# A change to a kernel

A Trainium2 kernel in Tile. Each change is traced through the code before it is run; then its result is given, and at the end why.

## The inputs

From the reference program:

~~~python
D_MODEL = 1024
BATCH = 1
SEQ = 512
DEPTH = 1
GRID_W = 64
CTX_LEN = 256
EPS = 1e-6
MLA_HEADS = 8
MLA_NOPE = 64
MLA_ROPE = 32
MLA_V_HEAD = 64
MLA_Q_LORA = 384
MLA_KV_LORA = 256
MLA_WIDTH = MLA_HEADS * MLA_V_HEAD
MLA_SCALE = (MLA_NOPE + MLA_ROPE) ** -0.5
ROPE_AXIS_DIM = MLA_ROPE // 2
ROPE_THETA = 10000.0
Q_BLOCK = 128
GLA_HEADS = 4
GLA_HEAD_K = 128
GLA_HEAD_V = 128
GLA_KEY = GLA_HEADS * GLA_HEAD_K
GLA_VALUE = GLA_HEADS * GLA_HEAD_V
GLA_QSCALE = GLA_HEAD_K ** -0.5
GATE_RANK = 16
GATE_NORM = 16.0
GLA_CHUNK = 64
D_FF = 2816
CONV_W = 3
IN_SPLITS = (MLA_Q_LORA, MLA_KV_LORA, MLA_ROPE, GLA_KEY, GLA_KEY, GLA_VALUE, GLA_VALUE, 2 * GATE_RANK, 2 * D_MODEL)
IN_COLS = sum(IN_SPLITS)
kernel_name = "hybrid_mla_gla_convglu_dit"
_drawn_inputs = setup_inputs
def setup_inputs(seed: int = 0) -> dict:
    key = jax.random.key(seed)
    ks = jax.random.split(key, 24)
    f32 = jnp.float32
    def normal(k, shape, s=1.0):
        return s * jax.random.normal(k, shape, f32)
    def dense(k, shape, fan_in, gain=1.0):
        return normal(k, shape, gain * fan_in ** -0.5)
    def norm_gain(k, shape):
        return 1.0 + normal(k, shape, 0.05)
    return {
        "x": normal(ks[0], (BATCH, SEQ, D_MODEL)),
        "c": normal(ks[1], (BATCH, D_MODEL)),
        "ctx": normal(ks[2], (BATCH, CTX_LEN, D_MODEL)),
        "c_ctx": normal(ks[3], (D_MODEL,)),
        "w_ada": dense(ks[4], (DEPTH, D_MODEL, 6 * D_MODEL), D_MODEL, 0.5),
        "b_ada": normal(ks[5], (DEPTH, 6 * D_MODEL), 0.01),
        "norm1_g": norm_gain(ks[6], (DEPTH, D_MODEL)),
        "w_in": dense(ks[7], (DEPTH, D_MODEL, IN_COLS), D_MODEL),
        "q_norm_g": norm_gain(ks[8], (DEPTH, MLA_Q_LORA)),
        "w_uq": dense(ks[9], (DEPTH, MLA_Q_LORA, MLA_HEADS * (MLA_NOPE + MLA_ROPE)), MLA_Q_LORA),
        "kv_norm_g": norm_gain(ks[10], (DEPTH, MLA_KV_LORA)),
        "w_ukv": dense(ks[11], (DEPTH, MLA_KV_LORA, MLA_HEADS * (MLA_NOPE + MLA_V_HEAD)), MLA_KV_LORA),
        "gla_w_decay": dense(ks[12], (DEPTH, 2, GATE_RANK, GLA_KEY), GATE_RANK),
        "gla_b_decay": normal(ks[13], (DEPTH, 2, GLA_KEY), 0.1),
        "gla_norm_g": norm_gain(ks[14], (DEPTH, GLA_HEAD_V)),
        "w_br_mla": dense(ks[15], (DEPTH, MLA_WIDTH, D_MODEL), MLA_WIDTH),
        "w_br_gla": dense(ks[16], (DEPTH, GLA_VALUE, D_MODEL), GLA_VALUE),
        "w_out": dense(ks[17], (DEPTH, D_MODEL, D_MODEL), D_MODEL),
        "norm2_g": norm_gain(ks[18], (DEPTH, D_MODEL)),
        "w_up": dense(ks[19], (DEPTH, D_MODEL, 2 * D_FF), D_MODEL),
        "conv_w": dense(ks[20], (DEPTH, CONV_W, CONV_W, D_FF), CONV_W * CONV_W),
        "conv_b": normal(ks[21], (DEPTH, D_FF), 0.01),
        "w_down": dense(ks[22], (DEPTH, D_FF, D_MODEL), D_FF),
        "final_g": norm_gain(ks[23], (D_MODEL,)),
    }
def setup_inputs(seed=0):
    import zlib
    import numpy as np
    out = dict(_drawn_inputs(seed))
    spreads = {}
    factors = {'ctx': 3.775,
     'c_ctx': 3.183,
     'b_ada': 5.415,
     'norm1_g': 4.866,
     'q_norm_g': 8.0,
     'w_uq': 4.111,
     'kv_norm_g': 8.0,
     'gla_w_decay': 3.211,
     'gla_b_decay': 8.0,
     'gla_norm_g': 8.0,
     'norm2_g': 3.533,
     'conv_b': 43.178}
    for name, (base, spread) in spreads.items():
        noise = np.random.default_rng([zlib.crc32(name.encode()), seed]).standard_normal(out[name].shape)
        drawn = base * np.exp(spread * noise) if base else spread * noise
        out[name] = jnp.asarray(drawn.astype(out[name].dtype))
    for name, factor in factors.items():
        out[name] = (out[name] * factor).astype(out[name].dtype)
    return out
~~~

## The kernel

This version passes the check below. Parts that the changes do not touch are left out, as marked.

~~~python
from contextlib import ExitStack
import numpy as np
import concourse.bass as bass
import concourse.tile as tile
from concourse import mybir
from concourse._compat import with_exitstack
F32 = mybir.dt.float32
F32R = mybir.dt.float32r
I32 = mybir.dt.int32
AF = mybir.ActivationFunctionType
ALU = mybir.AluOpType
AX = mybir.AxisListType
T = 512
C = 256
D = 1024
KT = 8
# ... lines 17 to 23 left out
ATT_SCALE = 96.0 ** -0.5
GQ_SCALE = 128.0 ** -0.5
CQ, CKV, CKR, CGQ, CGK, CGV, CGR, CLOW, CGA, CGB = (
    0, 384, 640, 672, 1184, 1696, 2208, 2720, 2752, 3776)
ROWS = [("c", 8), ("c_ctx", 8), ("norm1_g", 8), ("b_ada", 48), ("q_norm_g", 3), ("kv_norm_g", 2),
        ("gla_norm_g", 1), ("gla_b_decay", 8), ("norm2_g", 8), ("conv_b", 22)]
ROW0 = {}
_r = 0
for _n, _k in ROWS:
# ... lines 33 to 39 stand in the diff
    ident = np.eye(128, dtype=np.float32)
    twice_diag = np.ones((128, 128), np.float32) + ident
    below = ((i[:, None] % 64) < i[None, :64]).astype(np.float32)
    sel = np.zeros((128, 4), np.float32)
    for n in range(4):
        sel[n::32, n] = 1.0
    t = np.arange(T)
    inv = (np.float32(10000.0) ** (-np.arange(0, 16, 2, dtype=np.float32) / np.float32(16))).astype(np.float32)
    ar = (t // 64).astype(np.float32)[:, None] * inv
    ac = (t % 64).astype(np.float32)[:, None] * inv
    cos = np.concatenate([np.cos(ar), np.cos(ar), np.cos(ac), np.cos(ac)], 1).astype(np.float32)
    sin = np.concatenate([-np.sin(ar), np.sin(ar), -np.sin(ac), np.sin(ac)], 1).astype(np.float32)
    qt = np.zeros((128, T), np.float32)
    qt[0:64] = ATT_SCALE
    qt[64:96] = cos.T * np.float32(ATT_SCALE)
    qt[96:128] = -sin.T * np.float32(ATT_SCALE)
    kt = np.concatenate([cos.T, cos.T, -sin.T, sin.T], 0).astype(np.float32)
    return np.ascontiguousarray(
        np.concatenate([ident, sel, twice_diag, below, qt, kt], 1).astype(np.float32))
NCONST = 128 * 2 + 64 + 4
@with_exitstack
def block_kernel(ctx: ExitStack, tc: tile.TileContext, p, out):
    nc = tc.nc
    pinned, behind = set(), {}
    class Engine:
        def __init__(self, name, eng):
            self.name, self.eng = name, eng
        def __getattr__(self, op):
            fn = getattr(self.eng, op)
# ... lines 69 to 75 left out
    V, A, G, PE, SY = (Engine("V", nc.vector), Engine("A", nc.scalar), Engine("G", nc.gpsimd),
                       Engine("PE", nc.tensor), Engine("SY", nc.sync))
    cnt = [0]
    def tl(pool, shape, dt, tag, bufs=None):
        cnt[0] += 1
        kw = {} if bufs is None else {"bufs": bufs}
        return pool.tile(shape, dt, name=f"{tag}_{cnt[0]}", tag=tag, **kw)
    cpool = ctx.enter_context(tc.tile_pool(name="cpool", bufs=1))
    small = ctx.enter_context(tc.tile_pool(name="small", bufs=2))
    s4 = ctx.enter_context(tc.tile_pool(name="s4", bufs=30))
    st = ctx.enter_context(tc.tile_pool(name="st", bufs=4))
    psp = ctx.enter_context(tc.tile_pool(name="psp", bufs=4, space=bass.MemoryType.PSUM))
# ... lines 88 to 92 left out
    def S4(shape, dt=F32R):
        return tl(s4, shape, dt, "s4")
    def S4f():
        return S4([128, 1024], F32)
    def sm(n, tag, bufs=2):
        return tl(small, [128, n], F32, tag, bufs)
    def raw_tile():
        return tl(st, [128, 1024], F32, "raw", 3)
# ... lines 101 to 104 left out
    def tt(eng, out_, a, b, op):
        return eng.tensor_tensor(out=out_, in0=a, in1=b, op=op)
    def sub(eng, out_, a, b):
        return eng.tensor_tensor(out=out_, in0=a, in1=b, op=ALU.subtract)
    def split(hi, lo, src, eng=None):
        A.copy(hi, src)
        return sub(eng or G, lo, src, f(hi))
    def mm3(o, sh, sl, mh, ml, first, last):
        PE.matmul(o, lhsT=sh, rhs=mh, start=first, stop=False)
        PE.matmul(o, lhsT=sh, rhs=ml, start=False, stop=False)
        return PE.matmul(o, lhsT=sl, rhs=mh, start=False, stop=last)
    def mm(o, a, b, first=True, last=True):
        PE.matmul(o, lhsT=a, rhs=b, start=first, stop=last)
    def k3(t_, k, n):
        return t_[:, 0:k * n].rearrange("p (k n) -> p k n", k=k)
    def grp(ap, a):
        return ap.rearrange("p (a b) -> p a b", a=a)
# ... lines 122 to 125 left out
    def rstd(ss, n, inv_n):
        v, r, t = sm(n, f"rv{n}"), sm(n, f"rr{n}"), sm(n, f"rt{n}")
        V.tensor_scalar(out=v, in0=ss, scalar1=inv_n, scalar2=EPS, op0=ALU.mult, op1=ALU.add)
        V.tensor_scalar(out=r.bitcast(I32), in0=v.bitcast(I32), scalar1=-0.5, scalar2=1597463007.0,
                        op0=ALU.mult, op1=ALU.add)
        V.tensor_scalar(out=v, in0=v, scalar1=-0.5, scalar2=None, op0=ALU.mult)
        for _ in range(3):
# ... lines 133 to 140 left out
    def rstd_exp(ss, n, inv_n, v=None):
        r, t = sm(n, f"rr{n}"), sm(n, f"rt{n}")
        if v is None:
            v = sm(n, f"rv{n}")
            V.tensor_scalar(out=v, in0=ss, scalar1=-0.5 * inv_n, scalar2=-0.5 * EPS, op0=ALU.mult, op1=ALU.add)
        A.activation(r, v, AF.Ln, scale=-2.0)
        A.activation(r, r, AF.Exp, scale=-0.5)
        if n == 1:
            V.tensor_scalar(out=t, in0=r, scalar1=r, scalar2=v, op0=ALU.mult, op1=ALU.mult)
            V.tensor_scalar(out=r, in0=t, scalar1=1.5, scalar2=r, op0=ALU.add, op1=ALU.mult)
        else:
            tt(V, t, r, r, ALU.mult)
            tt(V, t, t, v, ALU.mult)
            V.scalar_tensor_tensor(out=r, in0=t, scalar=1.5, in1=r, op0=ALU.add, op1=ALU.mult)
# ... lines 155 to 161 stand in the diff
    def load_cols(w, c0, n=128, k0=0, k1=KT):
        r = raw_tile()
        load[0] = SY.dma_start(out=k3(r, k1 - k0, n), in_=w[:, k0:k1, c0:c0 + n])
        return r
    def split_w(r, n=1024, eng=None):
        h, l = whl()
        split(h[:, 0:n], l[:, 0:n], r[:, 0:n], eng)
        return h, l
    cst = tl(cpool, [128, NCONST], F32, "cst")
    pcol = tl(cpool, [128, 128], F32, "pcol")
    cwT = tl(cpool, [128, 198], F32, "cwT")
    ident = cst[:, 0:128]
    sel = cst[:, 128:132]
    twice_diag = cst[:, 132:260]
    below = cst[:, 260:324]
    ones = tl(cpool, [128, 1], F32, "ones")
    V.memset(ones, 1.0)
    one_r = tl(cpool, [128, 1], F32R, "one_r")
    V.memset(f(one_r), 1.0)
    csilu = tl(cpool, [128, KT], F32, "csilu")
    modsh2 = tl(cpool, [128, 8], F32, "modsh2")
    modsc2 = tl(cpool, [128, 8], F32, "modsc2")
    b1sc = tl(cpool, [128, 8], F32, "b1sc")
    b2sc = tl(cpool, [128, 8], F32, "b2sc")
    def cols(name, j, n):
# ... lines 187 to 196 stand in the diff
                    V.tensor_scalar(out=acc, in0=r3[:, k, :], scalar1=c_, scalar2=None, op0=ALU.mult)
                else:
# ... lines 199 to 207 stand in the diff
            if k == 0:
                V.tensor_scalar(out=acc, in0=r_[0][:, 0, :], scalar1=c_, scalar2=None, op0=ALU.mult)
            else:
                V.scalar_tensor_tensor(out=acc, in0=r_[k // 4][:, k % 4, :], scalar=c_, in1=acc, op0=ALU.mult,
                                       op1=ALU.add)
    def mod_small(acc, dst, add_cols, mul_cols):
        ps = pb()
        for i in range(2):
            mm(ps[:, i:i + 1], acc[:, i * 128:(i + 1) * 128], ones[:, 0:1])
        tt(V, dst, ps[:, 0:2], add_cols, ALU.add)
        if mul_cols is not None:
            tt(V, dst, dst, mul_cols, ALU.mult)
    def mod_fin(j, acc):
        j2 = 2 * (j % 4)
        if j < 4:
            mod_small(acc, modsh2[:, j2:j2 + 2], cols("b_ada", 24 + j2, 2), None)
        else:
            mod_small(acc, modsc2[:, j2:j2 + 2], b2sc[:, j2:j2 + 2], cols("norm2_g", j2, 2))
    def mp_tile():
        return sm(256, "mp", 2)
    def total(ps, hi, lo):
        for x in (hi, lo):
            mm(ps, one_r.broadcast_to([128, 128]), x, x is hi, x is lo)
    def mod_bcast(acc, dst):
        ps = pb()
        mm(ps[:, 0:256], ones.broadcast_to([128, 128]), acc)
        tt(V, dst, dst, ps[:, 0:256], ALU.add)
    begun, ended = [], [0]
    def mod_begin(tile_, acc=None):
        begun.append(mod_part(3072 + len(begun) * 256, mp_tile() if acc is None else acc, tile_))
# ... lines 238 to 241 left out
    hTh = [S4([128, 2, 512]) for _ in range(4)]
    hTl = [S4([128, 2, 512]) for _ in range(4)]
    cTh, cTl = [], []
    def lat(kt, a=0, n=512):
        return hTh[kt // 2][:, kt % 2, a:a + n], hTl[kt // 2][:, kt % 2, a:a + n]
    def cxt(kt, a=0, n=256):
        return cTh[kt // 4][:, kt % 4, a:a + n], cTl[kt // 4][:, kt % 4, a:a + n]
    def tok(kt, t):
        return lat(kt, t * 128, 128) if t < 4 else cxt(kt, (t - 4) * 128, 128)
    def proj(w, ps, tokens=lat, n=512):
        wh, wl = k3(w[0], 8, 128), k3(w[1], 8, 128)
        for k in range(KT):
# ... lines 254 to 256 left out
    LF = S4([128, 1024])
    lfs = LF[:, 0:768]
    wst = S4([128, 1024])
    oT = [None] * 4
    masks = S4f()
    cstat2, filler = masks[:, 0:512], masks[:, 512:1024]
    cstat = [grp(cstat2[:, 256 * i:256 * i + 256], KT) for i in range(2)]
    with tc.tile_pool(name="e1", bufs=1) as e1:
        def EK(n=768, dt=F32):
            return tl(e1, [128, n], dt, "kT", 4)
# ... lines 267 to 296 stand in the diff
            SY.dma_start(out=xs[t], in_=src)
        def load_wq(k):
            wq_raw.append(EK())
            SY.dma_start(out=wq_raw[k], in_=w_uq[:, k, :])
        def load_wkv(k):
            wkv_raw.append(raw_tile())
            SY.dma_start(out=wkv_raw[k], in_=w_ukv[:, k, :])
        kvw = [[S4([128, 4, 256]) for _ in range(2)] for _ in range(2)]
        wpair = []
        def split_latents(j, parts=(0, 1)):
            r = wraw[j]
# ... lines 308 to 311 left out
            for i in parts:
                (h_, l_), w = both[i]
                if len(parts) == 1 and i == 1:
                    V.tensor_copy(h_, w)
                    sub(G, l_, w, f(h_))
# ... lines 317 to 319 left out
        def split_wq(k):
            r3 = grp(wq_raw[k], 8)
            h_, l_ = whl()
            h3, l3 = grp(h_, 8), grp(l_, 8)
            for (a, b, c) in ((0, 96, 0), (96, 128, 64)):
                A.copy(h3[:, :, a:b], r3[:, :, c:c + b - a])
                sub(V, l3[:, :, a:b], r3[:, :, c:c + b - a], f(h3[:, :, a:b]))
# ... lines 327 to 329 left out
        def split_wkv(s, k):
            if k == 0:
                wkv[s] = (S4([128, 1024]), S4([128, 1024])) if s else whl()
            r4 = wkv_raw[k].rearrange("p (h s d) -> p h s d", h=8, s=2)[:, :, s, :]
            hv, lv = [grp(w[:, k * 512:(k + 1) * 512], 8) for w in wkv[s]]
            A.copy(hv, r4)
            sub(G, lv, r4, f(hv))
        def load_misc():
            src = k3(raw_tile(), 8, 128)
            SY.dma_start(out=src[:, :, 0:32], in_=w_in[:, :, CKR:CKR + 32])
            for x in range(2):
                SY.dma_start(out=src[:, :, 64 + 32 * x:80 + 32 * x], in_=w_in[:, :, CLOW + 16 * x:CLOW + 16 * x + 16])
            return src
        def split_misc(src):
            mh, ml_ = S4([128, 8, 128]), S4([128, 8, 128])
            sw_i = src[:, :, 0:32].rearrange("p k (a s d) -> p k a s d", a=2, s=2)
            sw_o = src[:, :, 32:64].rearrange("p k (a s d) -> p k a s d", a=2, s=2)
            lo_o = src[:, :, 64:128].rearrange("p k (x u d) -> p k x u d", x=2, u=2)
# ... lines 348 to 350 left out
            split(mh, ml_, src, V)
            return mh, ml_
        mr = []
        def misc_copy():
            mr.append(S4f())
            for d in range(2):
                A.copy(mr[0][64 * d:64 * d + 32, 0:512], mps[0][64 + 32 * d:96 + 32 * d, :])
        def misc_parts():
            for d in range(2):
                rw = slice(64 * d, 64 * d + 32)
                G.tensor_copy(lfs[rw, 0:512], mr[0][rw, 0:512])
                sub(G, lfs[64 * d + 32:64 * d + 64, 0:512], mr[0][rw, 0:512], f(lfs[rw, 0:512]))
        def decay_weights():
            r, wd2 = S4f(), S4([128, 2, 512])
            for d in range(2):
                SY.dma_start(out=r[64 * d:64 * d + 16, 0:512], in_=p["gla_w_decay"][0, d])
            for d in range(2):
                yield
                rw = slice(64 * d, 64 * d + 16)
                G.tensor_copy(wd2[rw, 0, :], r[rw, 0:512])
                yield
                sub(G, wd2[rw, 1, :], r[rw, 0:512], f(wd2[rw, 0, :]))
                for n in range(3):
                    SY.dma_start(out=f(wst)[64 * d + 16 * n:64 * d + 16 * n + 16, 512 * d:512 * d + 512],
                                 in_=f(wd2)[rw, n % 2, :])
        junk = tl(e1, [128, 1024], mybir.dt.bfloat16, "ph", 2)
        def squared(t0):
            ss = sm(2, "ssx2")
            for t in range(2):
                A.activation(junk, xs[t0 + t], AF.Square, accum_out=ss[:, t:t + 1])
            return ss
        def normalised(t, a, b):
            V.tensor_scalar(out=xs[t][:, a:b], in0=xs[t][:, a:b], scalar1=rx[t // 2][:, t % 2:t % 2 + 1], scalar2=None,
                            op0=ALU.mult)
        rx = [None, None, None]
        shc, scc = tl(small, [128, 8, 2], F32, "shc", 1), tl(small, [128, 8, 2], F32, "scc", 1)
        two, single = [p2(), p2()], [pb() for _ in range(4)]
        accK, accQ, accR, mp = *two, single[0], single[3]
        kb_ = [accK[:, 0:512], accK[:, 512:1024]]
# ... lines 390 to 397 stand in the diff
                        mm(mp[32 * g:32 * g + 32, 0:128], cstat[i][:, kt, :], ada[j][i][:, kt, :], (i, rnd) == (0, 0),
                           (i, rnd) == (1, 1))
# ... lines 400 to 407 stand in the diff
        tps = [0]
        def columns(j, ctx_, t0, n):
            tps[0] += not ctx_
            tp = (mp if j < 6 else single[2])[:, j % 2 * 256:j % 2 * 256 + 256] if ctx_ else single[1 + tps[0] % 2]
            for t in range(n):
                PE.transpose(tp[:, t * 128:(t + 1) * 128], xs[4 * ctx_ + t0 + t][:, j * 128:(j + 1) * 128], ident)
# ... lines 414 to 421 stand in the diff
        def kv_w(j, k):
            return [kvw[j // 4][i][:, j % 4, k * 128:(k + 1) * 128] for i in range(2)]
        def kv_latents(j, a, b):
            h_, l_ = lat(j, a, b - a)
            for k in range(2):
                mm3(kb_[k][:, a:b], *kv_w(j, k), h_, l_, j == 0 and a == 0, j == 7)
        def q_latents(j, a, b, k0=0, k1=3):
            h_, l_ = lat(j, a, b - a)
            for k in range(k0, k1):
                ws = slice(k * 128, (k + 1) * 128)
                mm3(qb_[k][:, a:b], wj[j][0][:, ws], wj[j][1][:, ws], h_, l_, j == 0 and a == 0, j == 7)
        def fill(ps, n, width=256):
# ... lines 434 to 457 stand in the diff
        V.reciprocal(sc_, se)
        tt(V, csilu, cc[:, 0:8], sc_[:, 0:8], ALU.mult)
# ... lines 460 to 485 stand in the diff
            normalised(t, 0, 256)
        for t in (1, 2):
            normalised(t, 256, 1024)
        tp = columns(0, 0, 2, 2)
        modulated(0, 0, 2, 2, tp)
        rows = modulation(1)
        tp = columns(1, 0, 0, 4)
        kv_latents(0, 256, 512)
        factors(1, rows)
        normalised(3, 256, 1024)
        split_latents(1)
        modulated(1, 0, 0, 4, tp)
        q_latents(0, 256, 512)
        load_ada(2)
        load_w(2)
        load_ada(3)
# ... lines 502 to 511 stand in the diff
                load_ada(5)
                load_w(5)
                load_x(4)
                load_x(5)
                SY.dma_start(out=cst[:, 132:NCONST], in_=p["consts"][:, 132:NCONST])
            elif j == 3:
                load_ada(6)
                load_w(6)
                load_ada(7)
                load_w(7)
            elif j == 4:
                for k in range(2):
                    load_wq(k)
                SY.dma_start(out=qtab, in_=p["consts"][:, NCONST:NCONST + 512])
                SY.dma_start(out=kcos[0:64, :], in_=p["consts"][0:64, NCONST + 512:NCONST + 1024])
                SY.dma_start(out=ksin[0:64, :], in_=p["consts"][64:128, NCONST + 512:NCONST + 1024])
# ... lines 528 to 531 left out
        def context(a, b):
            tp = [columns(kt, 1, 0, 2) for kt in range(a, b)]
            for kt in range(a, b):
                modulated(kt, 1, 0, 2, tp[kt - a])
        mraw_, ssc = [], sm(2, "ssx2")
        for j in range(1, 8):
            n = j + 1
            if n < 8:
                tp = columns(n, 0, 0, 4)
                rows = modulation(n)
            if j in (5, 6):
                for t in (4, 5):
# ... lines 544 to 557 stand in the diff
                factors(n, rows)
                q_latents(j, 0, 512, 0, 2)
                modulated(n, 0, 0, 4, tp)
                if j >= 5:
                    context(2 * j - 10, 2 * j - 8)
                q_latents(j, 0, 512, 2, 3)
            extra_loads(j)
            if j in (3, 4):
                A.activation(junk, xs[j + 1], AF.Square, accum_out=ssc[:, j - 3:j - 2])
            if j == 3:
                for _ in range(2):
                    cTh.append(S4([128, 4, 256]))
                    cTl.append(S4([128, 4, 256]))
            elif j == 4:
                rx[2] = rstd_exp(ssc, 2, 1.0 / D)
            elif j == 6:
                split_wq(0)
        pinned.discard("SY")
        def spread(ps, r_, n):
            for t in range(n):
                mm(ps[:, t * 128:(t + 1) * 128], r_[:, t:t + 1].broadcast_to([128, 128]), ident)
        def totals(ss, sq, n):
            for t in range(n):
                for i, s_ in enumerate(sq):
                    mm(ss[:, t:t + 1], s_[:, t * 128:(t + 1) * 128], ones[:, 0:1], i == 0, i == len(sq) - 1)
        def scaled(v, ss, width):
            V.tensor_scalar(out=v, in0=ss, scalar1=-0.5 / width, scalar2=-0.5 * EPS, op0=ALU.mult, op1=ALU.add)
        kvLh, kvLl, kvC = S4([128, 2, 512]), S4([128, 2, 512]), S4([128, 4, 256])
        def kvl(k, t=None):
            if t is None:
# ... lines 588 to 593 left out
        def misc(i, k0=0, k1=KT):
            tokens, n = ((lat, 512), (cxt, 256))[i]
            for k in range(k0, k1):
                h_, l_ = tokens(k)
                mm3(mps[i], mwh[:, k, :], mwl[:, k, :], h_, l_, k == 0, k == 7)
        def misc_out(i):
            n = (512, 256)[i]
            for d in range(2):
                src = mps[i][64 + 32 * d:96 + 32 * d, :]
                hi = lfs[64 * d:64 * d + 32, 512 * i:512 * i + n]
                A.copy(hi, src)
                sub(V, lfs[64 * d + 32:64 * d + 64, 512 * i:512 * i + n], src, f(hi))
        VV = [S4([128, 1024]) for _ in range(6)]
# ... lines 607 to 613 left out
        def q_table(qp):
            X = tl(e1, [128, 512], F32, "X", 1)
            tt(V, X, qp, qtab, ALU.mult)
            return X
        def q_parts(h, X):
            q2 = S4([128, 2, 512])
            A.copy(q2[:, 0, :], X)
            sub(G if h else V, q2[:, 1, :], X, f(q2[:, 0, :]))
# ... lines 622 to 649 left out
        def scores(h, n):
# ... lines 651 to 655 left out
            mx, rs = sm(1, "mx", 4), sm(1, "rs", 4)
            V.tensor_reduce(out=mx, in_=sp[:, 0:768], op=ALU.max, axis=AX.X, negate=True)
            pt = EP() if n < 2 else raw_tile()[:, 0:768]
            P[h].append(pt)
            open_.append((pt, rs, sp, mx))
        def exped():
            for pt, rs, sp, mx in open_:
                A.activation(pt, sp[:, 0:768], AF.Exp, bias=mx, accum_out=rs)
            exped_.extend(open_)
            open_.clear()
        def normed(n=4):
            for pt, rs, sp, mx in exped_[:n]:
                V.reciprocal(rs, rs)
                G.tensor_scalar(out=pt, in0=pt, scalar1=rs, scalar2=1.0, op0=ALU.mult, op1=ALU.mult)
            del exped_[:n]
        def heads_out(h, po):
            i, pr = h % 2, h // 2
            if i == 0:
                oT[pr] = S4([128, 2, 512])
# ... lines 675 to 679 left out
        def turned(h, s):
            half, kk = divmod(s, 3)
            tp = single[s % 2]
            for m in range(2):
                for n in range(2):
                    PE.transpose(tp[:, m * 256 + n * 128:m * 256 + (n + 1) * 128],
                                 P[h][2 * half + n][:, (2 * kk + m) * 128:(2 * kk + m + 1) * 128], ident)
# ... lines 687 to 690 left out
        def weighed(h, s, po, x2_):
            half, kk = divmod(s, 3)
            vs = slice(h * 128, (h + 1) * 128)
            for m in range(2):
                kt = 2 * kk + m
# ... lines 696 to 709 left out
        def gla_v(t, k0=0, k1=KT):
# ... lines 711 to 774 left out
        vq = sm(6, "rv6")
        def q_latent(k):
            g_ = col("q_norm_g", k)
            A.activation(qch[k], qb_[k], AF.Copy, scale=g_)
# ... lines 779 to 784 left out
        sk, sq = [EK() for _ in range(2)], []
        for k in range(2):
            A.activation(sk[k][:, 0:512], kb_[k], AF.Square)
# ... lines 788 to 792 left out
        sq.append(EK())
        A.activation(sq[0][:, 0:512], qb_[0], AF.Square)
# ... lines 795 to 798 left out
        for k in (1, 2):
            sq.append(EK())
            A.activation(sq[k][:, 0:512], qb_[k], AF.Square)
# ... lines 802 to 805 left out
        for k in range(2):
            V.scalar_tensor_tensor(out=kn[k][:, 0:512], in0=kb_[k], scalar=col("kv_norm_g", k), in1=rb[:, 0:512],
                                   op0=ALU.mult, op1=ALU.mult)
            if k == 0:
                sc = EK()
                A.activation(sc[:, 0:512], single[1], AF.Square)
# ... lines 812 to 825 left out
        spread(single[0], rq[:, 0:4], 4)
# ... lines 827 to 835 left out
        for k in range(2):
            V.scalar_tensor_tensor(out=kc[:, 256 * k:256 * k + 256], in0=cb_[k], scalar=col("kv_norm_g", k),
                                   in1=rb[:, 0:256], op0=ALU.mult, op1=ALU.mult)
        A.copy(kvC[:, 0:2, :], kc[:, 0:512].rearrange("p (k n) -> p k n", k=2))
        tt(V, qtab, qtab, single[0], ALU.mult)
# ... lines 841 to 846 left out
        kTh, kTl = [EK(768, F32R), EK(768, F32R)], [EK(768, F32R), EK(768, F32R)]
        A.copy(kTh[0][64:128, :], rot[0:64, :])
        sub(V, kTl[0][64:128, :], rot[0:64, :], f(kTh[0][64:128, :]))
        values(0, single[0])
        key_parts(0)
        q_mm(1, single[1])
        misc_out(1)
        key_parts(1)
        values_out(0, single[0])
        misc_copy()
        X1 = q_table(single[1])
        scores(0, 0)
        q_parts(1, X1)
        values(1, single[3])
        scores(0, 1)
        values(2, single[1])
# ... lines 863 to 866 left out
        values_out(1, single[3])
        scores(0, 2)
        normed()
        values_out(2, single[1])
# ... lines 871 to 873 left out
        values(3, single[2])
        step = turned(0, 0)
        exped()
        values_out(3, single[2])
        normed()
        pinned.discard("G")
        pend = None
        for h in range(NH):
            po = single[2 + h % 2]
# ... lines 883 to 891 left out
    def sigmoid(dst, ps):
        A.activation(dst, ps, AF.Exp, scale=-1.0)
        A.activation(dst, dst, AF.Ln, bias=1.0)
        return A.activation(dst, dst, AF.Exp, scale=-1.0)
    yT = [None] * GH
    m1 = [None] * 4
    gt1 = S4([128, 1024], F32)
    G.dma_start(out=gt1, in_=p["b_ada"][0:1, 2048:3072].broadcast_to([128, 1024]))
    gate_ = ctx.enter_context(tc.tile_pool(name="gate", bufs=1))
    gt2 = tl(gate_, [128, 1024], F32, "gt2")
    G.memset(gt2, 0.0)
    SY.dma_start(out=gt2[0:1, :], in_=p["b_ada"][0:1, 5120:6144])
# ... lines 904 to 911 stand in the diff
    with tc.tile_pool(name="egl", bufs=1) as eg:
        smask = LF[:, 768:1024].bitcast(mybir.dt.bfloat16)
        pinned.add("G")
        G.memset(smask, 1.0)
        G.memset(grp(smask, 4)[:, :, 0:1], 0.0)
        pinned.discard("G")
        one_c = ones[:, 0:1].broadcast_to([128, 256])
        def E2(tag, n, bufs):
# ... lines 920 to 923 left out
        def proj_kq(h):
            wk = split_w(load_cols(w_in, CGK + h * 128))
# ... lines 926 to 930 left out
            wq = split_w(load_cols(w_in, CGQ + h * 128))
# ... lines 932 to 934 left out
            A.activation(gq, qp, AF.Copy, scale=GQ_SCALE)
            return gk, gq
        def decay(h):
            zp, zc = p2(), [pb(), pb()]
            T1, T2, C1, C2 = E2("T1", 512, 2), E2("T2", 512, 2), E2("C1", 256, 1), E2("C2", 256, 1)
            for d in range(2):
                wd = wst[:, d * 512 + h * 128:d * 512 + (h + 1) * 128]
                mm(zp[:, d * 512:(d + 1) * 512], wd, lfs[:, 0:512])
                mm(zc[d][:, 0:256], wd, lfs[:, 512:768])
            z2 = (zp[:, 0:512], zp[:, 512:1024])
            c2 = (zc[0][:, 0:256], zc[1][:, 0:256])
            for t1, t2, z in ((T1, T2, z2), (C1, C2, c2)):
                for d in range(2):
                    bd = col("gla_b_decay", 4 * d + h)
                    A.activation(t1[:, d, :], z[d], AF.Abs, bias=bd)
                    V.tensor_scalar(out=t2[:, d, :], in0=z[d], scalar1=bd, scalar2=0.0, op0=ALU.add, op1=ALU.min)
                A.activation(t1, t1, AF.Exp, scale=-1.0)
                A.activation(t1, t1, AF.Ln, bias=1.0)
# ... lines 953 to 958 left out
            for d, (mi, la, tot) in enumerate(((63, 127, 255), (64, 0, 0))):
                B4 = grp(T1[:, d, :], 4)
                V.tensor_copy(ml[:, 0, 4 * d:4 * d + 4], B4[:, :, mi])
                V.tensor_copy(ml[:, 1, 4 * d:4 * d + 4], B4[:, :, la])
                sub(V, grp(T2[:, d, :], 4), B4, B4[:, :, mi:mi + 1].broadcast_to([128, 4, 128]))
# ... lines 964 to 966 left out
            A.activation(ml, ml, AF.Exp, scale=1.0 / 16)
            A.activation(T1, T2, AF.Exp, scale=1.0 / 16)
            A.activation(T2, T2, AF.Exp, scale=-1.0 / 16)
            A.activation(C1, C2, AF.Exp, scale=1.0 / 16)
# ... lines 971 to 973 left out
        def apply(kq, dec):
            gk, gq = kq
            T1, T2, C1, C2, ml = dec
            Qp, Qi = S4([128, 2, 512], F32), S4([128, 2, 512], F32)
            tt(G, C1, rep(gk[:, 512:768], 2), C1, ALU.mult)
# ... lines 979 to 985 left out
        def to_tokens(dec, Q):
            T1, T2, C1, C2, ml = dec
            Qp, Qi = Q
            tp, tc_ = p2(), pb()
            for d in range(2):
                for t in range(2):
                    PE.transpose(tc_[:, d * 256 + t * 128:d * 256 + (t + 1) * 128], C1[:, d, t * 128:(t + 1) * 128], ident)
            V.tensor_copy(C2, grp(tc_, 2))
            for d in range(2):
                for t in ORDER[d][:3]:
                    PE.transpose(tp[:, d * 512 + t * 128:d * 512 + (t + 1) * 128], Qi[:, d, t * 128:(t + 1) * 128], ident)
            A.copy(T1[:, 0, 0:384], tp[:, 0:384])
            A.copy(T1[:, 1, 128:512], tp[:, 640:1024])
            tt(V, g8(Qi), g8(Qp), each(ml[:, 0, :], 128), ALU.mult)
        def states(h, dec):
# ... lines 1001 to 1003 left out
            for d in range(2):
                for t in range(2):
                    mm(up[:, d * 512:d * 512 + 128], C2[:, d, t * 128:(t + 1) * 128], vh(h, 4 + t), t == 0, t == 1)
                for n in range(3):
                    t = ORDER[d][n]
                    mm(up[:, d * 512 + (n + 1) * 128:d * 512 + (n + 2) * 128], T1[:, d, t * 128:(t + 1) * 128], vh(h, t))
# ... lines 1010 to 1018 left out
        def output(h, dec, Q, St):
            K = dec[1]
            Qp, Qi = Q
            xy = grp(p2(), 4)
            lo_, hi_ = slice(0, 64), slice(64, 128)
            for t in range(4):
                xt = xy[:, t, :]
                c0, c1 = slice(t * 128, t * 128 + 64), slice(t * 128 + 64, t * 128 + 128)
                cs = slice(t * 128, t * 128 + 128)
                mm(grp(xt[hi_, :], 2)[:, :, lo_], K[:, 1, c1], Qp[:, 1, cs])
                mm(xt[lo_, 64:192], K[:, 0, c0], Qp[:, 0, cs])
                mm(xt[hi_, 64:128], K[:, 0, c1], Qp[:, 0, c1])
                mm(xt[lo_, 0:64], K[:, 1, c0], Qp[:, 1, c0])
# ... lines 1032 to 1035 left out
            for hf in range(2):
                rw = slice(64 * hf, 64 * hf + 64)
                V.copy_predicated(grp(Am, 4)[rw, :, rw], below.bitcast(I32).rearrange("p (a b) -> p a b", a=1)[rw]
# ... lines 1039 to 1060 left out
        def gate_out(h, on, gr):
            tp = pb()
# ... lines 1063 to 1065 left out
            V.scalar_tensor_tensor(out=gr, in0=tp, scalar=col("gla_norm_g", 0), in1=gr, op0=ALU.mult, op1=ALU.mult)
# ... lines 1067 to 1133 left out
        SY.dma_start(out=x2[t], in_=p["x"][0, t * 128:(t + 1) * 128, :])
    mg = [None] * 8
    wo = []
    def load_wo(k, tile_=raw_tile):
        r = tile_()
        load[0] = SY.dma_start(out=r, in_=w_out[:, k, :])
# ... lines 1140 to 1150 left out
    with tc.tile_pool(name="emg", bufs=1) as em_:
# ... lines 1152 to 1205 left out
        def w_out_norm(t):
            cs = slice(t * 128, (t + 1) * 128)
            mp = p2()
# ... lines 1209 to 1223 left out
        def transposed(t, xn):
            cs = slice(t * 128, (t + 1) * 128)
            for kk in range(2):
                tp = pb()
                for k in range(4):
                    PE.transpose(tp[:, k * 128:(k + 1) * 128], xn[:, (4 * kk + k) * 128:(4 * kk + k + 1) * 128], ident)
                ht = tl(em_, [128, 4, 128], F32, "ht2", 2)
                for k in range(4):
                    kt = 4 * kk + k
                    if t == 2 and kt == 2:
                        behind["V"] = over[0]
                    src = tp[:, k * 128:(k + 1) * 128]
                    if t == 3 and kk == 1:
                        A.activation(ht[:, k, :], src, AF.Identity, scale=modsc2[:, kt:kt + 1],
                                     bias=modsh2[:, kt:kt + 1])
# ... lines 1239 to 1262 left out
    with tc.tile_pool(name="eff", bufs=1) as ef:
        def up_out(i, ps):
# ... lines 1265 to 1272 left out
            for dy in (-1, 0, 1):
                for dx in (-1, 0, 1):
                    if dy == 0 and dx == 0:
                        continue
                    r0, r1 = max(0, -dy), 8 - max(0, dy)
                    c0, c1 = max(0, -dx), 64 - max(0, dx)
# ... lines 1279 to 1367 left out
        for n in range(NP):
# ... lines 1369 to 1371 left out
            wa = split_w(r, eng=G if n < 2 else V)
            r = raw_()
            SY.dma_start(out=r, in_=sums_[n][:, 0:1024])
            wb = whl()
            low = split(*wb, r, G if n < 2 else V)
            a, z = n == 0, n == NP - 1
            product(p1, first[n], 0, wa, 0, a, z)
            product(p6, first[n], 768, wa, 512, a, z)
            product(p7, first[n], 512, wb, 512, a, z)
            product(p5, first[n], 256, wb, 0, a, z)
            if n == 0:
                for k in range(NF - NL, NF):
                    last.append(S4f())
                    load[0] = SY.dma_start(out=last[-1], in_=w_down[:, k, :])
            elif n in (3, 4, 6, 7):
                r = last[len(wl_)]
                with tc.issue_after(low.ins):
                    tt(V, r, r, gt2, ALU.mult)
                    wl_.append((S4([128, 1024]), S4([128, 1024])))
# ... lines 1391 to 1393 left out
        u1, u2, u7, c22 = halves(S4f()), halves(S4f()), halves(S4f()), halves(S4f())
# ... lines 1395 to 1404 left out
        def back(n, which, w):
            z = n == NP - 1
            for x in which:
                if x == 2:
                    product(p2_, w[2], 0, w[0], 0, n == 0, z)
                elif x == 4:
# ... lines 1411 to 1413 left out
        x2 = [S4f() for _ in range(4)]
        for n in range(NP):
            if n:
                bw.append(back_weights(n))
            if n == NP - 4:
                with tc.issue_after(load[0].ins):
                    for t in (2, 3, 0, 1):
                        SY.dma_start(out=x2[t], in_=x2_[t])
                    SY.dma_start(out=fg, in_=p["final_g"].rearrange("(a b) -> a b", a=1).broadcast_to([128, 1024]))
# ... lines 1423 to 1427 left out
        def gated(t, half, src, plus):
            hs = slice(512 * half, 512 * half + 512)
            if src is not None:
                tt(V, plus, src, plus, ALU.add)
# ... lines 1432 to 1450 left out
        for t in range(4):
            last = t == 3
            o_t = S4f()
            parts = [(0, 512), (512, 768), (768, 1024)] if last else [(0, 512), (512, 1024)]
            ss = sm(len(parts), f"ssf{len(parts)}")
# ... lines 1456 to 1459 left out
            for i, (a, b) in enumerate(parts):
                if not last:
                    residual(t, a, b, acc[t][i])
                elif i == 0:
# ... lines 1464 to 1466 left out
                elif i == 1:
# ... lines 1468 to 1477 left out
                if last and i == 2:
                    V.scalar_tensor_tensor(out=o_t[:, a:b], in0=x2[t][:, a:b], scalar=1.0, in1=x2[t][:, a:b], op0=ALU.mult,
                                           op1=ALU.mult, accum_out=ss[:, i:i + 1])
                else:
                    A.activation(o_t[:, a:b], x2[t][:, a:b], AF.Square, accum_out=ss[:, i:i + 1])
                if not last or i == 0:
                    tt(G, x2[t][:, a:b], x2[t][:, a:b], fg[:, a:b], ALU.mult)
            s1 = sm(1, "ssg")
            tt(V, s1, ss[:, 0:1], ss[:, 1:2], ALU.add)
            if last:
                V.tensor_scalar(out=s1, in0=s1, scalar1=-0.5 / D, scalar2=-0.5 * EPS, op0=ALU.mult, op1=ALU.add)
                v = sm(1, "rv1")
                V.scalar_tensor_tensor(out=v, in0=ss[:, 2:3], scalar=-0.5 / D, in1=s1, op0=ALU.mult, op1=ALU.add)
# ... lines 1491 to 1493 left out
            for i in range(2):
                hs = slice(512 * i, 512 * i + 512)
                if last and i == 1:
                    V.scalar_tensor_tensor(out=x2[t][:, hs], in0=x2[t][:, hs], scalar=r2, in1=fg[:, hs], op0=ALU.mult,
                                           op1=ALU.mult)
                elif t == 2 and i == 0:
                    V.tensor_scalar(out=x2[t][:, hs], in0=x2[t][:, hs], scalar1=r2, scalar2=None, op0=ALU.mult)
                else:
# ... lines 1502 to 1517 stand in the diff
    with tile.TileContext(nc, **TC_KW) as tc:
        block_kernel(tc, args, out)
    r = run_bass_kernel_spmd(nc, [arrays], core_ids=[0])
    return r.results[0]["out_0_dram"]
~~~

## The check

Each version is built for the chip and then run in the instruction-level simulator with its race detector on. The run must end, and the outputs must be finite and agree with the reference within bounds. A version can fail by a data race, a semaphore race, a deadlock, NaN or inf, wrong values, a read of memory that it has not written, or a refusal by the build. The simulator fills memory that was never written with NaN and refuses most reads of bytes that still belong to an earlier tile. Tile gives a tile its slot at its first write; tiles of one tag take their slots in the order in which the code first writes them, while other ready work may be reordered; a deadlock over slots is found when the kernel is built.

## Change 1, to the kernel above

~~~diff
--- before.py
+++ after.py
@@ -33,7 +33,6 @@
     ROW0[_n] = _r
     _r += _k
 NROWS = _r
-NROW1 = ROW0["q_norm_g"]
 def _constants():
     k = {}
     i = np.arange(128)
@@ -155,7 +154,7 @@
         return r
     def view(name):
         return p[name][0].rearrange("(k p) n -> p k n", p=128)
-    w_in, w_ada, w_uq, w_ukv = view("w_in"), view("w_ada"), view("w_uq"), view("w_ukv")
+    w_in, w_uq, w_ukv = view("w_in"), view("w_uq"), view("w_ukv")
     w_brm, w_brg, w_out, w_up, w_down = (view("w_br_mla"), view("w_br_gla"), view("w_out"), view("w_up"),
                                          view("w_down"))
     load = [None]
@@ -187,10 +186,13 @@
         return pcol[:, ROW0[name] + j:ROW0[name] + j + n]
     def col(name, j):
         return cols(name, j, 1)
+    def ada_half(c0, i):
+        return p["ada_rest"][(c0 - 2048) // 256, i]
     def mod_part(c0, acc, tile_):
         for k0 in (0, 4):
-            r3 = k3(tile_(), 4, 256)
-            SY.dma_start(out=r3, in_=w_ada[:, k0:k0 + 4, c0:c0 + 256])
+            r = tile_()
+            SY.dma_start(out=r, in_=ada_half(c0, k0 // 4))
+            r3 = k3(r, 4, 256)
             for k in range(4):
                 c_ = csilu[:, k0 + k:k0 + k + 1]
                 if k0 + k == 0:
@@ -199,9 +201,10 @@
                     V.scalar_tensor_tensor(out=acc, in0=r3[:, k, :], scalar=c_, in1=acc, op0=ALU.mult, op1=ALU.add)
         return acc
     def mod_steps(c0, acc, tile_):
-        r_ = [k3(tile_(), 4, 256) for _ in range(2)]
+        r_ = [tile_() for _ in range(2)]
         for i in range(2):
-            load[0] = SY.dma_start(out=r_[i], in_=w_ada[:, 4 * i:4 * i + 4, c0:c0 + 256])
+            load[0] = SY.dma_start(out=r_[i], in_=ada_half(c0, i))
+        r_ = [k3(r, 4, 256) for r in r_]
         for k in range(KT):
             yield
             c_ = csilu[:, k:k + 1]
@@ -267,30 +270,20 @@
         def EP():
             return tl(e1, [128, 768], F32, "P", 4)
         qtab = tl(e1, [128, 512], F32, "qtab")
-        X0 = tl(e1, [128, 512], F32, "X", 1)
-        pk, pk2, pw = X0[:, 0:128], X0[:, 128:256], grp(X0[:, 256:512], 2)
         kcos, ksin = tl(e1, [128, 512], F32, "pl", 2), tl(e1, [128, 512], F32, "pl", 2)
         V.memset(cstat2, 0.0)
         V.memset(filler, 1.0)
         G.memset(f(wst), 0.0)
-        def load_rows(eng, name, k):
-            src = p[name]
-            if name == "c_ctx":
-                src = src.rearrange("(a b) -> a b", b=128)
-            elif name == "gla_b_decay":
-                src = src[0].rearrange("x (a b) -> (x a) b", b=128)
-            else:
-                src = src.rearrange("x (a b) -> (x a) b", b=128)
-            r0 = ROW0[name]
-            eng.dma_start(out=pk[r0:r0 + k, :] if r0 < NROW1 else pk2[r0 - NROW1:r0 - NROW1 + k, :], in_=src)
         ada, wraw, wj, xs, wq_raw, wkv_raw = {}, {}, {}, {}, [], []
         def load_ada(j):
-            ada[j] = S4([128, 8, 128], F32), k3(raw_tile(), 8, 128)
+            r = S4f(), raw_tile()
             for i in range(2):
-                SY.dma_start(out=ada[j][i], in_=w_ada[:, :, i * 1024 + j * 128:i * 1024 + j * 128 + 128])
-        def load_w(j):
-            wraw[j] = EK()
-            SY.dma_start(out=wraw[j][:, 0:640], in_=w_in[:, j, CQ:CQ + 640])
+                SY.dma_start(out=r[i], in_=p["ada_first"][j, i])
+            ada[j] = [k3(x, 8, 128) for x in r]
+        def load_w(j, a=0, b=640):
+            if j not in wraw:
+                wraw[j] = EK()
+            SY.dma_start(out=wraw[j][:, a:b], in_=w_in[:, j, CQ + a:CQ + b])
         def load_x(t):
             xs[t] = S4([128, 1024], F32)
             src = p["x"][0, t * 128:(t + 1) * 128, :] if t < 4 else p["ctx"][0, (t - 4) * 128:(t - 3) * 128, :]
@@ -390,8 +383,6 @@
         qb_ = [accQ[:, 0:512], accQ[:, 512:1024], accR]
         def modulation(j):
             for i in range(2):
-                if j == 0 and i == 1:
-                    fill(accK, 1, 128)
                 for rnd in range(2):
                     for g in range(4):
                         kt = 2 * g + rnd
@@ -400,8 +391,12 @@
             rows = EP()[:, 0:128]
             V.tensor_copy(rows, mp[:, 0:128])
             return rows
+        def first_modulation(i):
+            for kt in range(KT):
+                mm(mp[:, 2 * i:2 * i + 2], ada[0][i][:, kt, :], cstat[0][:, kt, 0:2], kt == 0, kt == 7)
         def factors(j, rows):
-            mm(mp[:, 0:4], rows, sel)
+            if rows is not None:
+                mm(mp[:, 0:4], rows, sel)
             V.tensor_scalar(out=shc[:, j, :], in0=mp[:, 0:2], scalar1=col("b_ada", j), scalar2=None, op0=ALU.add)
             V.tensor_scalar(out=scc[:, j, :], in0=mp[:, 2:4], scalar1=b1sc[:, j:j + 1], scalar2=col("norm1_g", j),
                             op0=ALU.add, op1=ALU.mult)
@@ -414,8 +409,12 @@
             return tp
         def modulated(j, ctx_, t0, n, tp):
             ht = EP()
-            A.activation(ht[:, 0:128 * n], tp[:, 0:128 * n], AF.Identity, scale=scc[:, j, ctx_:ctx_ + 1],
-                         bias=shc[:, j, ctx_:ctx_ + 1])
+            if (j, ctx_, t0) == (0, 0, 0):
+                V.tensor_scalar(out=ht[:, 0:128 * n], in0=tp[:, 0:128 * n], scalar1=scc[:, 0, 0:1],
+                                scalar2=shc[:, 0, 0:1], op0=ALU.mult, op1=ALU.add)
+            else:
+                A.activation(ht[:, 0:128 * n], tp[:, 0:128 * n], AF.Identity, scale=scc[:, j, ctx_:ctx_ + 1],
+                             bias=shc[:, j, ctx_:ctx_ + 1])
             h_, l_ = cxt(j) if ctx_ else lat(j, t0 * 128, n * 128)
             V.tensor_copy(h_, ht[:, 0:128 * n])
             sub(V, l_, ht[:, 0:128 * n], f(h_))
@@ -434,24 +433,19 @@
             for _ in range(n):
                 mm(ps[:, 0:width], filler[:, 0:128], filler[:, 0:width])
         pinned |= {"PE", "V", "A", "G", "SY"}
-        for name, k in ROWS[0:4]:
-            load_rows(A, name, k)
-        SY.dma_start(out=cst[:, 0:132], in_=p["consts"][:, 0:132])
+        A.dma_start(out=pcol[:, 0:NROWS], in_=p["cols"][:, 0:NROWS])
         load_x(0)
+        A.dma_start(out=cst[:, 0:132], in_=p["consts"][:, 0:132])
         load_x(1)
         load_ada(0)
-        load_w(0)
         load_x(2)
+        load_w(0, 384, 640)
         load_x(3)
+        load_w(0, 0, 384)
         load_ada(1)
         load_w(1)
-        fill(accK, 3)
-        fill(accK, 1, 128)
-        ps_ = single[1]
-        PE.transpose(ps_[:, 0:16], pk[0:16, :], ident[0:16, 0:16])
-        fill(accK, 2)
+        fill(accK, 8)
         cc = pcol[:, 0:16]
-        V.tensor_copy(cc, ps_[:, 0:16])
         se, sc_ = sm(16, "se", 1), sm(16, "sc_", 1)
         A.activation(se, cc, AF.Exp, scale=-1.0)
         V.tensor_scalar(out=se, in0=se, scalar1=1.0, scalar2=None, op0=ALU.add)
@@ -460,26 +454,27 @@
         V.tensor_copy(cstat[0][:, :, 0], csilu)
         tt(V, cstat[0][:, :, 1], cc[:, 8:16], sc_[:, 8:16], ALU.mult)
         G.tensor_copy(cstat[1][:, :, 2:4], cstat[0][:, :, 0:2])
-        ss = squared(0)
-        PE.transpose(single[2][:, 0:NROW1], pk[0:NROW1, :], ident[0:NROW1, 0:NROW1])
-        fill(accK, 1)
-        V.tensor_copy(pcol[:, 16:NROW1], single[2][:, 16:NROW1])
         for dst, j in ((b1sc, 8), (b2sc, 32)):
             V.tensor_scalar(out=dst, in0=pcol[:, ROW0["b_ada"] + j:ROW0["b_ada"] + j + 8], scalar1=1.0, scalar2=None,
                             op0=ALU.add)
+        ss = squared(0)
+        first_modulation(0)
+        fill(accK, 1, 128)
         rx[0] = rstd_exp(ss, 2, 1.0 / D)
         for t in range(2):
             normalised(t, 0, 256)
-        rows = modulation(0)
+        first_modulation(1)
         tp = columns(0, 0, 0, 2)
-        factors(0, rows)
-        fill(accK, 4, 128)
+        factors(0, None)
+        fill(accK, 5)
+        ss = sm(2, "ssx2")
+        A.activation(junk, xs[2], AF.Square, accum_out=ss[:, 0:1])
+        modulated(0, 0, 0, 2, tp)
         split_latents(0, [0])
-        modulated(0, 0, 0, 2, tp)
         split_latents(0, [1])
+        A.activation(junk, xs[3], AF.Square, accum_out=ss[:, 1:2])
         kv_latents(0, 0, 256)
         q_latents(0, 0, 256)
-        ss = squared(2)
         normalised(0, 256, 1024)
         rx[1] = rstd_exp(ss, 2, 1.0 / D)
         for t in (2, 3):
@@ -502,10 +497,7 @@
         load_w(3)
         def extra_loads(j):
             if j == 1:
-                for name, k in ROWS[4:]:
-                    load_rows(G, name, k)
-                for (dst, a, b) in ((pw[:, 0, :], 0, 128), (pw[0:70, 1, :], 128, 198)):
-                    G.dma_start(out=dst, in_=p["conv_w"][0].rearrange("a b (c d) -> (a b c) d", d=128)[a:b])
+                G.dma_start(out=cwT, in_=p["cols"][:, NROWS:NROWS + 198])
                 load_ada(4)
                 load_w(4)
             elif j == 2:
@@ -544,14 +536,6 @@
                     normalised(t, 512 * (j - 5), 512 * (j - 4))
             elif j == 7:
                 context(4, 8)
-            if j == 5:
-                ps_ = single[2 - tps[0] % 2]
-                n2 = NROWS - NROW1
-                PE.transpose(ps_[:, 0:n2], pk2[0:n2, :], ident[0:n2, 0:n2])
-                PE.transpose(ps_[:, 128:256], pw[:, 0, :], ident)
-                PE.transpose(ps_[:, 256:326], pw[0:70, 1, :], ident[0:70, 0:70])
-                V.tensor_copy(pcol[:, NROW1:NROWS], ps_[:, 0:n2])
-                V.tensor_copy(cwT, ps_[:, 128:326])
             kv_latents(j, 0, 512)
             if n < 8:
                 split_latents(n)
@@ -904,8 +888,9 @@
     def gate_part(j, pool):
         acc = gt2[:, j * 256:j * 256 + 256]
         for k0 in (0, 4):
-            r3 = k3(tl(pool, [128, 1024], F32, "wa", 2), 4, 256)
-            SY.dma_start(out=r3, in_=w_ada[:, k0:k0 + 4, 5120 + j * 256:5376 + j * 256])
+            r = tl(pool, [128, 1024], F32, "wa", 2)
+            SY.dma_start(out=r, in_=ada_half(5120 + j * 256, k0 // 4))
+            r3 = k3(r, 4, 256)
             for k in range(4):
                 V.scalar_tensor_tensor(out=acc, in0=r3[:, k, :], scalar=csilu[:, k0 + k:k0 + k + 1], in1=acc,
                                        op0=ALU.mult, op1=ALU.add)
@@ -1502,16 +1487,23 @@
                     A.activation(x2[t][:, hs], x2[t][:, hs], AF.Copy, scale=r2)
                 (A if last and i == 0 else SY).dma_start(out=out[0, t * 128:(t + 1) * 128, hs], in_=x2[t][:, hs])
 TC_KW = {"schedule_with_timeline_sim": True}
-_INS = ["x", "c", "ctx", "c_ctx", "w_ada", "b_ada", "norm1_g", "w_in", "q_norm_g", "w_uq", "kv_norm_g", "w_ukv",
-        "gla_w_decay", "gla_b_decay", "gla_norm_g", "w_br_mla", "w_br_gla", "w_out", "norm2_g", "w_up", "conv_w",
-        "conv_b", "w_down", "final_g"]
+_INS = ["x", "ctx", "b_ada", "w_in", "w_uq", "w_ukv", "gla_w_decay", "w_br_mla", "w_br_gla", "w_out", "w_up", "w_down",
+        "final_g"]
+def _laid_out(inputs):
+    a = {n: np.asarray(inputs[n]) for n in _INS}
+    w = np.asarray(inputs["w_ada"])[0]
+    a["ada_first"] = w[:, 0:2048].reshape(8, 128, 2, 8, 128).transpose(3, 2, 1, 0, 4).reshape(8, 2, 128, 1024)
+    a["ada_rest"] = w[:, 2048:].reshape(2, 4, 128, 16, 256).transpose(3, 0, 2, 1, 4).reshape(16, 2, 128, 1024)
+    rows = [np.asarray(inputs[n]).reshape(-1, 128) for n, _ in ROWS] + [np.asarray(inputs["conv_w"]).reshape(-1, 128)]
+    a["cols"] = np.concatenate(rows, 0).T
+    a["consts"] = _constants()
+    return {n: np.ascontiguousarray(x) for n, x in a.items()}
 def kernel(**inputs):
     import concourse.bacc as bacc
     from concourse.bass_utils import run_bass_kernel_spmd
     nc = bacc.Bacc("TRN2", target_bir_lowering=False, num_devices=1, dynamic_dma_scratch_size=4096)
     arrays, args = {}, {}
-    for name in _INS + ["consts"]:
-        a = _constants() if name == "consts" else np.ascontiguousarray(inputs[name])
+    for name, a in _laid_out(inputs).items():
         arrays[f"in_{name}_dram"] = a
         args[name] = nc.dram_tensor(f"in_{name}_dram", a.shape, mybir.dt.from_np(a.dtype), kind="ExternalInput").ap()
     out = nc.dram_tensor("out_0_dram", (1, T, D), F32, kind="ExternalOutput").ap()
~~~

### Trace

1. The hunks, in order.
- `NROW1` and the `w_ada` view are deleted.
- `ada_half` is added. `mod_part` and `mod_steps` load a whole tile from `ada_rest`, then view it through `k3`.
- `X0`, `pk`, `pk2`, `pw` and `load_rows` are deleted (tag "X", one buffer).
- `load_ada` loads from `ada_first`; `load_w` takes a column range.
- `modulation` loses its j == 0 fill. `first_modulation` writes `mp[:, 0:4]` (`single[3]`). `factors` may skip the `sel` product.
- `modulated` gets a Vector branch for (0, 0, 0).
- The prologue has one DMA into `pcol`, `cst` moved to the A queue, other fills, no transposes of `pk`, and moved squares.
- `cwT` is loaded by a G DMA. The j == 5 transposes go.
- `gate_part` loads from `ada_rest`.
- The host builds `ada_first`, `ada_rest` and `cols`, and `_INS` shrinks.

2. Does `ada_rest` hold what the old slice held? Columns 2048..6143 number 4096 = 16 × 256. Reshape (2,4,128,16,256) gives row = 512a + 128b + p and column = 2048 + 256m + n. Transpose (3,0,2,1,4) gives (m, a, p, b, n), flattened to [128, 1024] with b*256+n inside. `k3(r, 4, 256)[:, k, :]` reads b = k, and `k0 // 4` is a. For `c0` = 3072 the index is 4. The eighth step has `c0` = 4864, index 11. `gate_part` with j = 0 has 5120, index 12; j = 3 has 5888, index 15. All are inside 16 and match the old `w_ada[:, k0:k0+4, c0:c0+256]`.

3. Does `ada_first` match? Reshape (8,128,2,8,128) makes row = 128kt + p and column = 1024i + 128j + c. Transpose (3,2,1,0,4) gives (j, i, p, kt, c). The old source was column i*1024 + j*128 with all kt; `k3(x, 8, 128)[:, kt, :]` is the same block. Destination and source are both [128, 1024].

4. The shape of `r` in `mod_part` and `mod_steps` depends on `tile_`. The printed candidates `raw_tile` and `S4f` are [128, 1024], and so is the "wa" tile. The callers are left out, so nothing more can be said there.

5. `cols`: the ROWS counts are 8+8+8+48+3+2+1+8+8+22 = 116 = `NROWS`. `conv_w` has 9 × 2816 / 128 = 198 rows. The array is 314 × 128, transposed to [128, 314]. `cols[:, 0:116]` fills `pcol[:, 0:116]`; `cols[:, 116:314]` fills all 198 columns of `cwT`. The old code put conv rows 0..127 and 128..197 into `cwT` in that order, so the order is unchanged. `c_ctx` reshapes to 8 rows and `gla_b_decay` to (x a), as before. The host writes every input row in the order that `ROW0` assumes.

6. Who writes `pcol` before its reads? `A.dma_start(out=pcol[:, 0:NROWS], ...)` precedes `A.activation(se, cc, ...)`, and Tile draws that dependency with a semaphore on the tile. Queue order would not be enough, since the Trainium skill's DMA page says only the full increment shows landed data. `b1sc` and `b2sc` read columns 32..39 and 56..63, inside 116. The later names `q_norm_g` through `conv_b` are now present from the start, so the j == 5 copy is not missed. `cwT` is written at j == 1, long before the convolution; its G DMA is fp32 to fp32.

7. `cst[:, 0:132]` on the A queue and `cst[:, 132:NCONST]` on SY cover disjoint bytes. The first `ident` use is now `columns(0, 0, 0, 2)`, a tracked read after the DMA. The fills read only `filler`, set by `V.memset(filler, 1.0)`.

8. `load_w(0, 384, 640)` allocates `wraw[0]` and `load_w(0, 0, 384)` reuses it because of `if j not in wraw`. Columns 0..639 are all written once, from `CQ` = 0 plus the same offsets. Tag "kT" sees one tile as before. The other calls use the defaults.

9. `first_modulation`: `lhsT` is `ada[0][i][:, kt, :]`, K = 128 and M = 128; `rhs` is `cstat[0][:, kt, 0:2]`, N = 2. The output [128, 2] goes to `mp[:, 0:2]` and `mp[:, 2:4]`. `cstat[0]` is [128, 8, 32] with c in column 0 and the context in column 1, so `mp[:, 0:2]` is the shift and `mp[:, 2:4]` the scale, each with a row per channel. `factors` reads exactly that, and the old `rows`/`sel` product produced the same layout. Operands are fp32 in SBUF and the output is PSUM.

10. Does the second group's start destroy the first? `start` at i = 1, kt = 0 clears written bits over the whole 2 KiB bank. The Trainium skill's PSUM page says bits are cleared and not data, and harm comes only to a group still open. Group 0 closed at kt = 7 before, because `first_modulation(0)` is issued entirely first. `mp[:, 0:2]` keeps its data and V reads it after both. Then `modulation(1)` starts afresh on every quadrant at `(0, 0)`, after the reads of `factors(0, None)`.

11. Fills write within `accK[:, 0:256]` with start. `kv_latents(0, 0, 256)` comes after the last `fill(accK, 5)` and starts both banks. `kv_latents(0, 256, 512)` has start false and finds clear bits in columns 256..511, since the last start cleared the bank and only 0..255 were written since. It overwrites there. No fill falls between the two halves.

12. The Vector branch computes `tp * scc + shc`, with `in0` in PSUM and two [128, 1] fp32 scalars in SBUF. It is legal with one PSUM tensor, and equal to Identity with scale and bias. Output is an SBUF `EP` tile, then `V.tensor_copy(h_, ...)` reads it with a tracked dependency.

13. Slots. "P" loses one early tile (`rows` of step 0). "X" is now written first in `q_table`, with no earlier holder. "ssx2" has three tiles in two slots: the third, `ssc`, needs the first, whose last reader is in `rstd_exp` for `rx[0]`. In s4, `hTh[0]` is now first written before `kvw`; by then `masks`, `wst`, four x tiles and two ada tiles hold 8 of 30, so the swap cannot starve. "raw": `load_ada(3)` is the fourth and waits for `first_modulation(1)`, issued earlier and dependent only on loads already queued.

14. Pinned order cycles? A: the Exp into `se`, squares 0 and 1, Ln, Exp, square of `xs[2]`, one split copy, square of `xs[3]`. V: `csilu`, `b1sc`, rstd, `normalised`, `factors`, `modulated`. PE: fills, group 0, group 1, `columns`. V's `factors` waits for PE's group 1 and PE's `columns` waits for V's `normalised`, which comes earlier on V. Each wait points backwards in program order. `ss` is fully written by both accumulators before `rx[1]`, and both squares precede `normalised` of tiles 2 and 3.

15. The j == 5 removal leaves `single[2 - tps[0] % 2]` unused at that point, so it takes away only a writer and its reads; `tps` is untouched. `_INS` drops `c`, `c_ctx`, `norm1_g`, `conv_w` and others. Every printed `p[...]` names `x`, `ctx`, `b_ada`, `gla_w_decay`, `final_g`, `consts`, `cols`, `ada_first` or `ada_rest`, or a retained view.

16. Nothing printed leads to a failure. The riskiest new access is the read of `mp[:, 0:4]` after two start groups in one bank; the `kt == 0, kt == 7` bounds close it, since each group is whole before the next clears bits. The residue is the hidden `tile_` callers. The forecast is that the version passes.

Verdict before the run: it passes the check (chance of passing: 92 in 100).

### Result

The version passed the check.

## Why change 1 passed

A near version read memory that it had not written, or went out of bounds:

~~~text
RuntimeError: Attempt to read data for sbuf tensor kT_45_132 (id: 44) accessed memory that's uninitialized
~~~

From that version to this one:

~~~diff
--- before.py
+++ after.py
@@ -282,5 +282,5 @@
             ada[j] = [k3(x, 8, 128) for x in r]
         def load_w(j, a=0, b=640):
-            if a == 0 or j not in wraw:
+            if j not in wraw:
                 wraw[j] = EK()
             SY.dma_start(out=wraw[j][:, a:b], in_=w_in[:, j, CQ + a:CQ + b])
~~~

The easiest place to break is the split load of the first latent weights. `load_w(0, 384, 640)` runs first, then `load_w(0, 0, 384)`. With `if j not in wraw:` the first call makes `wraw[0]` and the second finds it, so both DMAs fill one "kT" tile and columns 0 to 639 are all written.

In the near version the test was `if a == 0 or j not in wraw:`. The second call has a = 0, so it replaced `wraw[0]` with a fresh `EK()`. Columns 384 to 639 had gone to the abandoned tile, and the new one received only 0 to 383. `split_latents(0, ...)` takes `r = wraw[j]`, and the kv weights lie at 384 to 639, so it reads bytes never written. The message names a "kT" tile, `kT_45_132`, and uninitialized memory; `tl` numbers its tiles, and counting the calls in order, with each `p2()` and `pb()` taken as one, gives 43 for the first tile of j = 0 and 45 for the second, so the named tile is the replacement. The message does not name the reading instruction, but the split is the printed reader of `wraw[0]`. The other calls load 0 to 640 at once and were never at risk.

The deciding rule comes from the code and the message: a second `tile()` under one name is a different tile, and the simulator refuses most reads of unwritten bytes.

The trace in hindsight. The forecast was right. Step 8 decided it: it quotes `if j not in wraw`, sees that the second call reuses the tile, and counts columns 0 to 639 as written once, which is what the near version lacks. Step 16 ranked the `mp[:, 0:4]` groups as riskiest, while the near run broke the tile reuse of step 8. The pass settles, for the simulator, the doubt of step 4 about tiles handed in by left-out callers and the slot order of step 13, which rested partly on unprinted lines. The chip behaviour is not run.

To carry over. When one load is split into column ranges that share a helper which also makes the tile, run the calls in order and check that every range lands in the tile the name holds at the first read.
